# A change to a kernel

A Trainium2 kernel in raw Bass. Each change is traced through the code before it is run; then its result is given, and at the end why.

## The inputs

From the reference program:

~~~python
D_MODEL = 1024
BATCH = 1
SEQ = 256
DEPTH = 1
N_HEADS = 8
N_KV_HEADS = 2
HEAD_DIM = 64
WINDOW = 128
BLOCK = 128
ATTN_Q = N_HEADS * HEAD_DIM
ATTN_KV = N_KV_HEADS * HEAD_DIM
N_BUCKETS = 32
MAX_EXACT = N_BUCKETS // 2
MAX_DISTANCE = 128
GM_WIDTH = 512
GM_GROUPS = 4
GM_GROUP_DIM = GM_WIDTH // GM_GROUPS
GM_CHUNK = 128
IN_WIDTH = ATTN_Q + 2 * ATTN_KV + 2 * GM_WIDTH + 2 * D_MODEL
N_GROUPS = 4
EXPERTS_PER_GROUP = 8
N_EXPERTS = N_GROUPS * EXPERTS_PER_GROUP
TOP_K = 2
D_EXPERT = 512
MOE_BLOCK = 128
EPS = 1e-6
NEG = -1e30
DEPTH_2 = 2
CHUNK = 64
CONV_CH = 512
CONV_WIDTH = 3
GLA_HEADS = 4
GLA_DK = 64
GLA_DV = 128
GLA_KW = GLA_HEADS * GLA_DK
GLA_VW = GLA_HEADS * GLA_DV
GATE_RANK = 16
GATE_NORMALIZER = 16.0
GATE_LOG_MIN = -1.0
MIX_WIDTH = CONV_CH + GLA_VW
IN_WIDTH_2 = 3 * CONV_CH + 2 * GLA_KW + 2 * GLA_VW + GATE_RANK
D_FF = 2816
N_EXPERTS_2 = 8
D_FF_EXPERT = 2816
N_DENSE = (DEPTH_2 + 1) // 2
N_MOE = DEPTH_2 // 2
LN_EPS = 1e-5
RMS_EPS = 1e-6
def setup_inputs(seed=0):
    out = dict(first_inputs(seed))
    for name, value in second_inputs(seed + 1).items():
        if name != "x":
            out[name + "_2"] = value
    return out
def setup_inputs(seed=0):
    import zlib
    import numpy as np
    out = dict(_drawn_inputs(seed))
    spreads = {}
    factors = {'sinks': 4.456,
     'gm_ln_g': 3.038,
     'gm_ln_b': 2.764,
     'b_router_g': 8.0,
     'b_router_e': 3.885,
     'gk_b_2': 7.548,
     'gla_norm_w_2': 5.591}
    for name, (base, spread) in spreads.items():
        noise = np.random.default_rng([zlib.crc32(name.encode()), seed]).standard_normal(out[name].shape)
        drawn = base * np.exp(spread * noise) if base else spread * noise
        out[name] = jnp.asarray(drawn.astype(out[name].dtype))
    for name, factor in factors.items():
        out[name] = (out[name] * factor).astype(out[name].dtype)
    return out
~~~

## The kernel

This version passes the check below. Parts that the changes do not touch are left out, as marked.

~~~python
from contextlib import ExitStack
import math
import numpy as np
import concourse.bass as bass
from concourse import mybir
F32 = mybir.dt.float32
I32 = mybir.dt.int32
ALU = mybir.AluOpType
ACT = mybir.ActivationFunctionType
AX = mybir.AxisListType.X
P = 128
HALF = 64
D = 1024
KD = D // P
T = 256
TT = T // P
CH = 512
SLOTS = 6
# ... lines 19 to 25 stand in the diff
RMS_EPS = 1e-6
LN_EPS = 1e-5
# ... lines 28 to 41 left out
ADA_CHUNKS = 6 * D // CH
# ... lines 43 to 45 left out
GH, DK, DV, CK = 4, 64, 128, 64
# ... lines 47 to 50 left out
def bucket_starts():
    n = np.arange(1, 4 * MAX_DISTANCE)
    large = MAX_EXACT + (np.log(n.astype(np.float32) / np.float32(MAX_EXACT))
                         / np.float32(math.log(MAX_DISTANCE / MAX_EXACT))
                         * np.float32(BUCKETS - MAX_EXACT)).astype(np.int32)
    bucket = np.where(n < MAX_EXACT, n, np.minimum(large, BUCKETS - 1))
    return [float(n[np.argmax(bucket >= b)]) for b in range(1, BUCKETS)]
class Count:
    def __init__(self, sem):
        self.sem, self.n = sem, 0
class Ring:
# ... lines 62 to 68 left out
    def loop(self, n, body):
        base, loads = self.seq, list(self.loads)
# ... lines 71 to 77 left out
def build(nc, a, out):
    with ExitStack() as ctx:
        def sb(name, shape, dt=F32):
            return ctx.enter_context(nc.sbuf_tensor(name, shape, dt))
        def sem(name):
            return ctx.enter_context(nc.semaphore(name))
        ring = sb("ring", [P, SLOTS, SLOT])
        x = sb("x", [P, TT, D])
        hT = sb("hT", [P, KD, T])
        tok = sb("tok", [P, TT, D])
        gB = sb("gB", [P, 2, D])
        rowB = sb("rowB", [P, 2, D])
        arena = sb("arena", [P, 13824])
        ident = sb("ident", [P, P])
# ... lines 92 to 102 left out
        colC = sb("colC", [P, 7, KD])
        w_router = sb("w_router", [P, KD, 36])
# ... lines 105 to 112 stand in the diff
        rt = sb("rt", [P, 320])
        vecC = rt[0:7 * KD, 0:P]
# ... lines 115 to 122 left out
        band_mask = sb("band_mask", [P, 2, P])
# ... lines 124 to 127 left out
        def view(start, *shape):
            n = int(np.prod(shape))
            v = arena[:, start:start + n]
            if len(shape) == 2:
                v = v.rearrange("p (a b) -> p a b", a=shape[0])
            if len(shape) == 3:
                v = v.rearrange("p (a b c) -> p a b c", a=shape[0], b=shape[1])
            return v
        bias = view(0, HEADS, 384)
# ... lines 137 to 144 left out
        gaT = view(9728, KD, T)
        gbT = view(11776, KD, T)
# ... lines 147 to 160 stand in the diff
        vecB = arena[0:96, 13440:13568]
        cbT = view(0, 4, T)
# ... lines 163 to 192 left out
        ps = ctx.enter_context(nc.psum_tensor("ps", [P, 8, CH], F32))
        ring_full = [sem(f"ring_full{i}") for i in range(SLOTS)]
        ring_free = sem("ring_free")
        gate_piece = [sem(f"gate_piece{i}") for i in range(PIECES)]
        up_block = sem("up_block")
        down_piece = [sem(f"down_piece{i}") for i in range(PIECES)]
        tail_full = {n: sem(f"tail_{n}") for n in ("gate", "up", "down")}
        unit_free, tail_free = sem("unit_free"), sem("tail_free")
        v_full, v_free, a_full, a_free = sem("v_full"), sem("v_free"), sem("a_full"), sem("a_free")
        PH = [{n: sem(f"{n}_{ph}") for n in ("gate_full", "up_full", "silu_done", "hid_ready", "y_free", "y_full",
                                             "side_full", "side_free", "pick_ready")}
              for ph in ("moe1", "ffn", "moe2")]
        ada_step, ada_cols, cleared = (sem(s) for s in ("ada_step", "ada_cols", "cleared"))
        ada_full = [sem(f"ada_full{i}") for i in range(2)]
        got_x, got_vec, got_pos, got_spatial, got_router, got_rows = (
# ... lines 208 to 216 stand in the diff
                 "probs_ready", "pT_ready", "ya_ready", "yb_ready", "merged_ready", "rows_used",
                 "router_logits", "glow_ready", "gk_abs", "gk_exp1", "gk_ready", "gla_in", "gla_scores",
                 "states_ready", "o_normed", "mix_ready", "sink_ready", "dve_step", "layer_used", "x_ready", "mod_read", "scale_ready", "chosen_ready", "fits_ready", "x_normed", "conv_ready")
        S = {s: Count(sem(s)) for s in names}
        H = {s: c.sem for s, c in S.items()}
        silu_c, exps_done, sink_exp, gk_e, gk_l, router_exp = (
            sem(s) for s in ("silu_c", "exps_done", "sink_exp", "gk_e", "gk_l", "router_exp"))
# ... lines 224 to 234 left out
        down_w = slot(moe2_slot(2), CH // P, D)
        tail_gate_w = ring[:, moe2_slot(3), 0:KD * TAIL].rearrange("p (k n) -> p k n", k=KD)
# ... lines 237 to 245 stand in the diff
        @block.sync
        def _(sp):
            r = Ring()
            def load(parts):
                s, _, free = r.take(len(parts))
                if free is not None:
                    sp.wait_ge(ring_free, free)
                at = 0
                for src in parts:
                    kt, n = src.shape[1], src.shape[2]
                    sp.dma_start(ring[:, s, at:at + kt * n].rearrange("p (k n) -> p k n", k=kt), src)\
                      .then_inc(ring_full[s], 16)
                    at += kt * n
# ... lines 259 to 263 left out
            def load_at(at, i, j, src):
                s, _, free = at(i, j)
                kt, n = src.shape[1], src.shape[2]
                sp.wait_ge(ring_free, free)
                sp.dma_start(slot(s, kt, n), src).then_inc(ring_full[s], 16)
            def expert_cols(w, e, c0, n):
                return w[bass.ds(e, 1), :, c0:c0 + n].rearrange("o (k p) n -> p (o k) n", p=P)
            def expert_spans(w, e):
                return w[bass.ds(e, 1), :, :].rearrange("o (p k) n -> p (o k) n", p=P)
            def expert_rows(w, e, c0, n):
# ... lines 274 to 280 stand in the diff
            s, _, free = r.take(8)
            assert free is None
            for half in range(2):
                q_src = w[:, half * 256:half * 256 + 256].rearrange("(k p) (j d) -> p j k d", p=P, d=HD)
                for j in range(4):
                    sp.dma_start(slot(s, KD, CH)[:, :, j * P + half * HD:j * P + half * HD + HD], q_src[:, j])\
# ... lines 287 to 308 left out
            for layer in range(2):
# ... lines 310 to 313 left out
                if layer == 0:
                    def load_ffn_down(u):
                        src = a["ffn_w_down_2"][0][u * CH:u * CH + W2[u], :]
                        load([src.rearrange("(k p) n -> p k n", p=P)])
                    def load_chunk(c):
                        if c < 2:
                            sp.wait_ge(H["mix_ready"], 2)
                        else:
                            sp.wait_ge(ada_step, KD * (c - 1))
# ... lines 323 to 337 left out
            def load_unit(e, c0, waits):
                gate, up, down = expert_cols(wg, e, c0, CH), expert_cols(wu, e, c0, CH), expert_rows(wd, e, c0, CH)
                for p in range(PIECES):
                    sp.wait_ge(*waits(p))
                    sp.dma_start(gate_w[:, KP * p:KP * (p + 1), :], gate[:, KP * p:KP * (p + 1), :])\
                      .then_inc(gate_piece[p], 16)
                sp.wait_ge(*waits(PIECES))
# ... lines 345 to 347 left out
                for f in range(PIECES):
                    sp.wait_ge(*waits(PIECES + 1 + f))
                    sp.dma_start(down_w[:, f:f + 1, :], down[:, f:f + 1, :]).then_inc(down_piece[f], 16)
            def load_tail(e, waits):
                c0 = UNITS * CH
                sp.wait_ge(*waits[0])
                sp.dma_start(tail_gate_w, expert_cols(wg, e, c0, TAIL)).then_inc(tail_full["gate"], 16)
                sp.wait_ge(*waits[1])
                sp.dma_start(tail_up_w, expert_cols(wu, e, c0, TAIL)).then_inc(tail_full["up"], 16)
                sp.wait_ge(*waits[2])
                sp.dma_start(tail_down_w, expert_rows(wd, e, c0, TAIL)).then_inc(tail_full["down"], 16)
# ... lines 359 to 369 left out
            sp.wait_ge(H["x_ready"], 1)
            sp.dma_start(out[0].rearrange("(t p) d -> p t d", p=P), x[:, :, :]).then_inc(stored, 16)
            sp.wait_ge(stored, 16)
        @block.gpsimd
        def _(pool):
            n = [0]
            def const(ins, wait=True):
                n[0] += 1
# ... lines 378 to 383 stand in the diff
            const(pool.memset(ones[:, :], 1.0), wait=False)
            const(pool.memset(triu[:, :], 1.0))
            const(pool.affine_select(out=triu[:, :], in_=triu[:, :], compare_op=ALU.is_ge, fill=0.0, base=0,
                                     pattern=[[1, P]], channel_multiplier=-1))
            const(pool.memset(strict[:, :], 1.0))
            const(pool.affine_select(out=strict[:, :], in_=strict[:, :], compare_op=ALU.is_ge, fill=0.0, base=-1,
                                     pattern=[[1, P]], channel_multiplier=-1))
            pool.memset(stat[:, 117:118], 1.0).then_inc(first_consts, 1)
# ... lines 392 to 407 stand in the diff
            const(pool.affine_select(out=chunk_triu[:, :], in_=chunk_triu[:, :], compare_op=ALU.is_ge, fill=0.0,
                                     base=0, pattern=[[1, P]], channel_multiplier=-1))
            const(pool.memset(chunk_triu[0:CK, CK:P], 0.0))
            const(pool.memset(chunk_tril[:, :], 1.0))
            const(pool.affine_select(out=chunk_tril[:, :], in_=chunk_tril[:, :], compare_op=ALU.is_ge, fill=0.0,
                                     base=-1, pattern=[[-1, P]], channel_multiplier=1))
            const(pool.memset(chunk_tril[CK:P, 0:CK], 0.0))
            const(pool.iota(iota[:, :], [[1, SL]], base=0, channel_multiplier=0, allow_small_or_imprecise_dtypes=True))
            for i in range(8):
# ... lines 417 to 446 stand in the diff
                pool.wait_ge(H["hT_ready"], 2 + 4 * layer)
                pool.wait_ge(a_free, A_HT[layer])
# ... lines 449 to 453 left out
            def load_rows(n, one, two):
                pool.wait_ge(H["rows_used"], n)
                for i, v in enumerate((one, two)):
                    pool.dma_start(rowB[:, i, :], v.partition_broadcast(P)).then_inc(got_rows, 16)
# ... lines 458 to 464 left out
        def _(act):
            def load(dst, src, s):
                act.dma_start(dst, src, allow_slow_non_contiguous=True).then_inc(s, 16)
            load(vecA[0:48, :], a["b_ada"][0].rearrange("(r p) -> r p", p=P), got_vec)
            load(vecA[48:56, :], a["c"][0].rearrange("(r p) -> r p", p=P), got_vec)
            load(vecA[56:64, :], a["norm1_g"][0].rearrange("(r p) -> r p", p=P), got_vec)
            load(vecA[64:72, :], a["norm2_g"][0].rearrange("(r p) -> r p", p=P), got_vec)
            load(vecA[72:80, :], a["c_2"][0].rearrange("(r p) -> r p", p=P), got_vec)
            load(vecA[80:104, :], a["conv_w_2"].rearrange("l j (r p) -> (l j r) p", p=P), got_vec)
# ... lines 474 to 503 stand in the diff
                na[0] += 1
                return 4 + (na[0] - 1) % 4
            def transposed(shift):
                for t in range(TT):
                    bank = group()
                    for j in range(4):
                        ins = act.activation(hT[:, 4 + j, t * P:(t + 1) * P], ps[:, bank, j * P:(j + 1) * P],
                                             ACT.Identity, scale=scale_col[:, 4 + j:5 + j], bias=shift[:, 4 + j:5 + j])
                    ins.then_inc(a_free, 1)
            def sec(s, m=0):
                return modT[:, m, s * KD:(s + 1) * KD]
            def ada_copies(m, c0, c1):
# ... lines 516 to 524 stand in the diff
                               ACT.Gelu_apprx_tanh).then_inc(a_free, 1)
            for t in range(TT):
                bank = group()
                act.activation(gv[:, t, :], ps[:, bank, :], ACT.Gelu_apprx_tanh).then_inc(a_free, 1)
            for gate, c0 in ((gaT, 4), (gbT, 8)):
                for g in range(4):
# ... lines 531 to 533 left out
                    act.activation(gate[:, 2 * g:2 * g + 2, :], ps[:, bank, :].rearrange("p (a b) -> p a b", a=2),
                                   ACT.Sigmoid).then_inc(a_free, 1)
            ada_copies(1, 0, 4)
            for g in range(6):
# ... lines 538 to 540 left out
                for i in range(nh):
                    w = CH // nh
                    ins = act.activation(prob[:, g, i * w:(i + 1) * w], prob[:, g, i * w:(i + 1) * w], ACT.Exp,
                                         bias=stat[:, 16 + st + i:17 + st + i], accum_out=stat[:, 32 + st + i:33 + st + i])
# ... lines 545 to 582 left out
            def tokens(spans):
                for t in range(TT):
                    for half in range(2):
                        bank = group()
                        dst, src = h_tok[:, t, half * CH:(half + 1) * CH], ps[:, bank, :]
                        if spans:
                            q = CH // KD
                            dst = h_tok[:, t, :].rearrange("p (k q) -> p q k", k=KD)[:, half * q:(half + 1) * q, :]
                            src = src.rearrange("p (q k) -> p q k", k=KD)
# ... lines 592 to 602 left out
            for layer in range(2):
# ... lines 604 to 612 left out
                act.activation(enbT, ps[:, bank, :].rearrange("p (a b) -> p a b", a=2), ACT.Exp, scale=-1.0)\
                   .then_inc(a_free, 1)
                bank = group()
                act.activation(er, ps[:, bank, :].rearrange("p (a b) -> p a b", a=2), ACT.Exp).then_inc(a_free, 1)
                for t in range(TT):
                    bank = group()
                    act.activation(sg_tok[:, t, :], ps[:, bank, :], ACT.Silu).then_inc(a_free, 1)
# ... lines 620 to 635 left out
        def _(dve):
            nv, nf = [0], [0]
            def step(ins, name="dve_step", wait=True):
                c = S[name]
                c.n += 1
                ins.then_inc(c.sem, 1)
                if wait:
                    dve.wait_ge(c.sem, c.n)
                return ins
            def group():
                nf[0] += 1
                dve.wait_ge(v_full, nf[0])
                nv[0] += 1
                return (nv[0] - 1) % 4
            def freed(ins):
                ins.then_inc(v_free, 1)
            def freed_wait(ins):
                ins.then_inc(v_free, 1)
                dve.wait_ge(v_free, nv[0])
# ... lines 655 to 658 left out
            b = group()
            freed(dve.tensor_copy(colA[:, :], ps[:, b, 0:104]))
# ... lines 661 to 667 stand in the diff
            step(dve.tensor_scalar(lo_r, posrow, 65535, None, ALU.bitwise_and))
            ci = stat[:, 0:4].bitcast(I32)
# ... lines 670 to 674 left out
            for t, (lo, w) in enumerate(((0, P), (P, T))):
                step(dve.tensor_scalar(dist[:, lo:lo + w], posf[:, 2, 0:w], stat[:, 4 + t:5 + t], -65536.0,
# ... lines 677 to 684 stand in the diff
               .then_inc(quads_ready, 1)
            prev, cur = dist[:, P:2 * P], dist[:, 2 * P:3 * P]
            step(dve.tensor_tensor(prev, prev, strict[:, :], ALU.mult), wait=False)
            step(dve.scalar_tensor_tensor(out=cur, in0=strict[:, :], scalar=1.0, in1=cur, op0=ALU.subtract, op1=ALU.mult))
            dve.tensor_tensor(prev, prev, cur, ALU.subtract).then_inc(dist_ready, 1)
            dve.wait_ge(dist_ready, 1)
            for t in range(2):
                b = group()
                freed_wait(dve.tensor_tensor(wsT[:, 2 * t:2 * t + 2, :], ps[:, b, 0:256].rearrange("p (a b) -> p a b", a=2),
                                             triu[:, :].unsqueeze(1).to_broadcast([P, 2, P]), ALU.mult))
            def gates(m, one):
                for g in range(2):
# ... lines 697 to 721 stand in the diff
                v, bits, t = (newton[:, 8 * i:8 * i + n] for i in range(3))
                step(dve.tensor_scalar(v, src, mul, eps, ALU.mult, ALU.add))
# ... lines 724 to 738 left out
            def transposed(scale, shift):
                for t in range(TT):
                    b = group()
                    for k in range(4):
                        ins = dve.tensor_scalar(hT[:, k, t * P:(t + 1) * P], ps[:, b, k * P:(k + 1) * P],
                                                scale[:, k:k + 1], shift[:, k:k + 1], ALU.mult, ALU.add)
                    freed(ins)
                dve.wait_ge(v_free, nv[0])
# ... lines 747 to 768 stand in the diff
            b = group()
# ... lines 770 to 775 stand in the diff
                for t in range(TT):
                    step(dve.tensor_tensor(v[:, t, :], v[:, t, :], g, ALU.mult))
# ... lines 778 to 791 left out
            def layer_norm(w, v, eps, done="dve_step"):
# ... lines 793 to 797 left out
                step(dve.tensor_copy(stat[:, 80:82], stat[:, 108:112].rearrange("p (a b) -> p a b", b=2)[:, :, 1]))
                rstd(stat[:, 82:84], stat[:, 80:82], 1.0, eps)
# ... lines 800 to 806 stand in the diff
            for t in range(TT):
                ins = stats(gv, t, 0)
            step(ins)
            layer_norm(512, gv, RMS_EPS)
            affine(gv, rowB[:, 0, 0:512], rowB[:, 0, 512:1024])
# ... lines 812 to 818 stand in the diff
                b = group()
                step(dve.tensor_tensor(tok[:, t, 0:512].rearrange("p (a b) -> p a b", a=4), bank4(b), bsB[:, :, :], ALU.add))
                freed(dve.tensor_tensor(guT[:, :, t * P:(t + 1) * P], guT[:, :, t * P:(t + 1) * P],
                                        tok[:, t, 0:512].rearrange("p (a b) -> p a b", a=4), ALU.mult))
            dve.wait_ge(v_free, nv[0])
            step(dve.memset(stat[:, 125:126], 0.0), "yb_ready", wait=False)
# ... lines 825 to 837 stand in the diff
                h0 = 4 * g if g < 2 else 2 * (g - 2)
                st = h0 if g < 2 else 8 + h0
                bv = bias[:, h0:h0 + nh, 0:P] if g < 2 else bias[:, h0:h0 + nh, P:384]
                b = group()
                pg = prob[:, g, :].rearrange("p (a b) -> p a b", a=nh)
                freed_wait(dve.scalar_tensor_tensor(out=pg, in0=ps[:, b, :].rearrange("p (a b) -> p a b", a=nh),
# ... lines 844 to 853 left out
            dve.wait_ge(a_free, A_GB)
# ... lines 855 to 860 left out
            for g in range(6):
# ... lines 862 to 864 left out
                step(dve.tensor_tensor(pg, pg, stat[:, 32 + st:32 + st + nh].unsqueeze(2)
                                       .to_broadcast([P, nh, CH // nh]), ALU.mult), "probs_ready", wait=False)
            for g in range(6):
                b = group()
                freed_wait(dve.tensor_copy(pT[:, g, :], ps[:, b, :]))
                step(dve.memset(stat[:, 126:127], 0.0), "pT_ready", wait=False)
# ... lines 871 to 873 left out
            dve.wait_ge(v_free, nv[0])
            step(dve.memset(stat[:, 120:121], 0.0), "ya_ready", wait=False)
            ada_columns(1, 4, 5)
            for g in range(4):
                b = group()
                freed_wait(dve.tensor_tensor(gaT[:, 2 * g:2 * g + 2, :], gaT[:, 2 * g:2 * g + 2, :], bank2(b), ALU.mult))
# ... lines 880 to 883 left out
            def gated_sum(g, keep, cuts):
                for c0, c1 in cuts:
                    for t in range(TT):
                        b = group()
                        freed_wait(dve.tensor_tensor(tok[:, t, c0:c1], ps[:, b, 0:c1 - c0], gB[:, g, c0:c1], ALU.mult))
# ... lines 889 to 977 left out
            def ada_sums(c):
# ... lines 979 to 981 left out
                part = ada_part[:, c % 2, :]
                for k in range(KD):
                    src = ada_w[:, c % 2, k, :]
# ... lines 985 to 1150 left out
            for layer in range(2):
# ... lines 1152 to 1184 left out
                step(dve.scalar_tensor_tensor(out=q2T, in0=q2T, scalar=DK ** -0.5, in1=ebT, op0=ALU.mult, op1=ALU.mult),
                     wait=False)
# ... lines 1187 to 1221 left out
                for tap in range(3):
                    for c in range(4):
                        w = colA[:, 80 + layer * 12 + tap * 4 + c:81 + layer * 12 + tap * 4 + c]
                        src = zT[:, c, tap:tap + T]
# ... lines 1226 to 1310 left out
        def _(pe):
            r = Ring()
            nv, na = [0], [0]
            owed = [0]
            owed_to = [ring_free]
            def mm(*args, **kw):
                ins = pe.matmul(*args, **kw)
                if owed[0]:
                    ins.then_inc(owed_to[0], owed[0])
                    owed[0] = 0
                    return None
                return ins
# ... lines 1323 to 1332 left out
            def gv_():
                if nv[0] >= 4:
                    pe.wait_ge(v_free, nv[0] - 3)
                nv[0] += 1
                return (nv[0] - 1) % 4
            def ga_():
                if na[0] >= 4:
                    pe.wait_ge(a_free, na[0] - 3)
                na[0] += 1
                return 4 + (na[0] - 1) % 4
# ... lines 1343 to 1346 left out
            def transposes(src, n, rows_, bank, rid=P):
                for j in range(n):
                    last = tr(ps[0:P, bank, j * rows_:(j + 1) * rows_], src(j), ident[0:rid, 0:rid])
                return last
# ... lines 1351 to 1353 left out
            pe.transpose(ps[:, gv_(), 0:96], vecB, ident[0:96, 0:96]).then_inc(v_full, 1)
            pe.wait_ge(got_spatial, 32)
            for t in range(2):
                transposes(lambda j: prob[:, 0, (2 * t + j) * P:(2 * t + j + 1) * P], 2, P, gv_()).then_inc(v_full, 1)
            row_group = {}
            def ada_product(m, c):
                s = take()
                bank = ga_()
                for half in range(2):
                    for g in range(4):
                        k = 4 * half + g
                        last = mm(ps[32 * g:32 * g + 32, bank, :], csT[:, m, k:k + 1].to_broadcast([P, 32]),
                                  slot(s, KD, CH)[:, k, :], start=(half == 0), stop=(half == 1))
                last.then_inc(a_full, 1)
                free()
                row_group[m, c] = na[0]
            def ada_turn(m, c, bank, at):
                pe.wait_ge(a_free, row_group[m, c])
                for f in range(4):
                    for h in range(2):
                        lo = f * P + h * HALF
                        last = mm(ps[h * HALF:(h + 1) * HALF, bank, at + f:at + f + 1], ada_rows[m, c][:, lo:lo + HALF],
                                  quad_sum[:, :], start=True, stop=True)
                return last
            def gates(m):
                pe.wait_ge(H["gate_cols" if m else "mod_read"], m or 1)
                for s in (G1, G2):
                    for half in range(2):
# ... lines 1382 to 1386 left out
                        last.then_inc(v_full, 1)
# ... lines 1388 to 1394 left out
            def hT_ready(n):
                pe.wait_ge(H["hT_ready"], n)
                pe.wait_ge(a_free, na[0])
# ... lines 1398 to 1408 left out
            def h_rhs(k):
                return hT[:, k, :]
            def h_lhs(k, t):
# ... lines 1412 to 1426 stand in the diff
            s = take(8)
            for g in range(2):
                feature_major(slot(s, KD, CH), h_rhs, (2 * g, 2 * g + 1), gv_()).then_inc(v_full, 1)
            free()
            s = take()
            feature_major(slot(s, KD, T), h_rhs, (0,), gv_()).then_inc(v_full, 1)
            bank = gv_()
# ... lines 1434 to 1439 stand in the diff
            free()
            s = take()
            for t in range(TT):
                token_major(h_lhs, slot(s, KD, CH), t, 0, CH, ga_()).then_inc(a_full, 1)
            free()
            for part in range(2):
                turned = gv_()
                for c in range(2):
# ... lines 1448 to 1451 left out
                    for g in range(2):
                        feature_major(slot(s, KD, CH), h_rhs, (2 * g, 2 * g + 1), ga_()).then_inc(a_full, 1)
# ... lines 1454 to 1456 left out
                last.then_inc(v_full, 1)
# ... lines 1458 to 1460 left out
            for t in range(TT):
# ... lines 1462 to 1465 left out
                last.then_inc(v_full, 1)
            bank = gv_()
            ada_turn(1, 0, bank, 0)
            ada_turn(1, 1, bank, 4).then_inc(v_full, 1)
# ... lines 1470 to 1473 left out
            for g in range(6):
# ... lines 1475 to 1477 left out
                for i in range(nh):
                    hd = h0 + i
                    base, j = HD * (hd // GROUP_HEADS), hd % GROUP_HEADS
                    q0, keys = (0, P) if g < 2 else (P, T)
                    last = mm(ps[:, bank, i * keys:(i + 1) * keys], qT[base:base + HD, j, q0:q0 + P],
                                     kT[base:base + HD, 0:keys], start=True, stop=True)
                last.then_inc(v_full, 1)
            bank = gv_()
            ada_turn(1, 2, bank, 0)
            ada_turn(1, 3, bank, 4).then_inc(v_full, 1)
            pe.wait_ge(H["yb_ready"], 1)
            s = take()
            for g in range(4):
                feature_major(slot(s, 4, D), lambda k: guT[:, k, :], (2 * g, 2 * g + 1), gv_(), kt=4).then_inc(v_full, 1)
            free()
            ada_product(1, 4)
            for g in range(6):
                pe.wait_ge(H["probs_ready"], g + 1)
                transposes(lambda j: prob[:, g, j * P:(j + 1) * P], 4, P, gv_()).then_inc(v_full, 1)
            for blk in range(2):
                pe.wait_ge(H["pT_ready"], 2 + 4 * blk)
                bank = gv_()
                for hd in range(HEADS):
                    base, kv = HD * (hd % 2), hd // GROUP_HEADS
# ... lines 1502 to 1560 left out
            def ada_columns(c):
                pe.wait_ge(ada_step, KD * (c + 1))
                for f in range(4):
                    for h in range(2):
                        lo = f * P + h * HALF
                        last = mm(ps[h * HALF:(h + 1) * HALF, 6, 4 * c + f:4 * c + f + 1],
                                  ada_part[:, c % 2, lo:lo + HALF], ones[:, 0:1], start=True, stop=True)
                last.then_inc(ada_cols, 1)
# ... lines 1569 to 1813 left out
            for layer in range(2):
# ... lines 1815 to 1854 left out
                for par in range(2):
                    base, bank = DK * par, gv_()
# ... lines 1857 to 1874 left out
                for par in range(2):
                    base, bank = DK * par, gv_()
                    for t in range(TT):
                        for f in range(2):
                            at = (2 * t + f) * P
                            hd = 2 * f + par
# ... lines 1881 to 1976 left out
~~~

## The check

Each version is built for the chip and then run in the instruction-level simulator with its race detector on. The run must end, and the outputs must be finite and agree with the reference within bounds. A version can fail by a data race, a semaphore race, a deadlock, NaN or inf, wrong values, a read of memory that it has not written, or a refusal by the build. The simulator fills memory that was never written with NaN and refuses most reads of bytes that still belong to an earlier tile.

## Change 1, to the kernel above

~~~diff
--- before.py
+++ after.py
@@ -19,7 +19,7 @@
 SLOT = KD * CH
 FU = 256
 HEADS, HD, GROUP_HEADS = 8, 64, 4
-POOL_HEADS = (6, 7)
+QUAD = 4
 ATTN_SCALE = HD ** -0.5
 BUCKETS, MAX_EXACT, MAX_DISTANCE = 32, 16, 128
 NEG = -1e30
@@ -105,8 +105,11 @@
         b_router = sb("b_router", [P, 36])
         w_router2 = sb("w_router2", [P, KD, NE2])
         poscol = sb("poscol", [P, TT], I32)
-        relD = sb("relD", [P, BUCKETS * HEADS])
-        starts = sb("starts", [P, BUCKETS + 1])
+        rel = sb("rel", [P, 2, HEADS])
+        rel_step = sb("rel_step", [P, HEADS])
+        quad_mask = sb("quad_mask", [P, QUAD])
+        table = sb("table", [P, QUAD, HEADS])
+        starts = sb("starts", [P, BUCKETS])
         sinkB = sb("sinkB", [P, HEADS])
         stat = sb("stat", [P, 128])
         newton = sb("newton", [P, 24])
@@ -147,14 +150,13 @@
         dist = view(3584, 384)
         dist_lo = view(3968, 384)
         near = dist[:, 0:2 * P]
-        mask_v = view(3968, 2 * P)
-        mask_w = rowB[:, 1, 0:2 * P]
+        passed = view(6144, 8, CH)
+        reached = [gB[:, i // 2, i % 2 * CH:(i % 2 + 1) * CH] for i in range(4)] + \
+                  [hT[:, 2 * i:2 * i + 2, :].rearrange("p a b -> p (a b)") for i in range(4)]
         ada_rows = {(m, c): ada_row[:, :] if c % 2 == 0 else view(13312, CH) if (m, c) == (1, 11) else rowB[:, 1, CH:D]
                     for m in range(2) for c in range(ADA_CHUNKS)}
-        pool_add = (view(4352, 2 * P), view(4736, 2 * P))
         posf = view(10880, 4, T)
         posrow = view(11904, T).bitcast(I32)
-        relB = view(12160, BUCKETS * HEADS)
         wsT = view(5120, 4, P)
         bsB = view(5632, 4, P)
         vecA = arena[0:104, 13312:13440]
@@ -208,9 +210,10 @@
             sem(s) for s in ("got_x", "got_vec", "got_pos", "got_spatial", "got_router", "got_rows"))
         got_layer, got_gains = sem("got_layer"), sem("got_gains")
         stored = sem("stored")
-        consts_step, first_consts, bias_started, consts_ready = (
-            sem(s) for s in ("consts_step", "first_consts", "bias_started", "consts_ready"))
-        dist_ready, bias_pool, pool_step = sem("dist_ready"), sem("bias_pool"), sem("pool_step")
+        consts_step, first_consts, masks_ready, consts_ready = (
+            sem(s) for s in ("consts_step", "first_consts", "masks_ready", "consts_ready"))
+        rel_cleared, got_rel = sem("rel_cleared"), sem("got_rel")
+        dist_ready, table_ready, reached_ready = sem("dist_ready"), sem("table_ready"), sem("reached_ready")
         act_step = sem("act_step")
         quads_ready = sem("quads_ready")
         names = ("cols_ready", "gate_cols", "tokens_normed", "hT_ready", "qkv_ready", "vn_ready", "scores_ready",
@@ -237,9 +240,10 @@
         tail_up_w = ring[:, moe2_slot(3), KD * TAIL:2 * KD * TAIL].rearrange("p (k n) -> p k n", k=KD)
         tail_down_w = slot(moe2_slot(4), TAIL // P, D)
         C_IN2 = [(1536, 2048), (0, 512), (2048, 2560), (512, 1024), (1024, 1536), (2560, 3072)]
-        A_GV = 4 + 2 + 4
+        SPREAD_GROUP = [2 + i + (i >= 8) + (i >= 12) for i in range(16)]
+        A_GV = 4 + 2 + 4 + 16
         A_GB = A_GV + 2 * ADA_CHUNKS - 8
-        A_FIRST = 2 + 12 + 2 + 4 + 2 * ADA_CHUNKS
+        A_FIRST = 2 + 12 + 2 + 4 + 2 * ADA_CHUNKS + 16
         A_HT = [A_FIRST - 4 - 3, A_FIRST + 24]
         A_MIX = [A_FIRST + 12 * layer for layer in range(2)]
         W_OUT_CUTS = [(0, 512), (512, 1024)]
@@ -274,7 +278,7 @@
                 return w[bass.ds(e, 1), c0:c0 + n, :].rearrange("o (k p) n -> p (o k) n", p=P)
             load_chunks(a["w_ada"][0], 0, 1)
             sp.wait_ge(got_vec, 112)
-            sp.wait_ge(got_pos, 64)
+            sp.wait_ge(got_pos, 48)
             sp.wait_ge(got_spatial, 32)
             load_chunks(a["w_ada"][0], 1, 4)
             w = a["w_in"][0]
@@ -378,6 +382,7 @@
                 ins.then_inc(consts_step, 1)
                 if wait:
                     pool.wait_ge(consts_step, n[0])
+            pool.memset(rel[:, :, :], 0.0).then_inc(rel_cleared, 1)
             const(pool.memset(ident[:, :], 0.0))
             const(pool.affine_select(out=ident[:, :], in_=ident[:, :], compare_op=ALU.not_equal, fill=1.0, base=0,
                                      pattern=[[-1, P]], channel_multiplier=1), wait=False)
@@ -392,16 +397,18 @@
             const(pool.iota(starts[:, 0:MAX_EXACT], [[1, MAX_EXACT]], base=0, channel_multiplier=0,
                             allow_small_or_imprecise_dtypes=True))
             const(pool.memset(starts[:, 0:1], -3e38), wait=False)
-            for b, s in enumerate(bucket_starts()[MAX_EXACT - 1:] + [3e38]):
+            for b, s in enumerate(bucket_starts()[MAX_EXACT - 1:]):
                 const(pool.memset(starts[:, b + MAX_EXACT:b + MAX_EXACT + 1], s), wait=False)
-            const(pool.memset(bias[:, :, :], 0.0), wait=False)
+            const(pool.memset(quad_mask[:, :], 0.0))
+            for g in range(QUAD):
+                const(pool.memset(quad_mask[BUCKETS * g:BUCKETS * (g + 1), g:g + 1], 1.0))
             const(pool.memset(band_mask[:, :, :], 0.0))
             for part, (sign, base) in enumerate(((-1, 0), (1, -1))):
                 const(pool.affine_select(out=band_mask[:, part, :], in_=band_mask[:, part, :],
                                          compare_op=ALU.is_ge, fill=NEG, base=base,
                                          pattern=[[sign, P]], channel_multiplier=-sign), wait=False)
             pool.wait_ge(consts_step, n[0])
-            pool.memset(stat[:, 118:119], 1.0).then_inc(bias_started, 1)
+            pool.memset(stat[:, 118:119], 1.0).then_inc(masks_ready, 1)
             pool.dma_start(rowB[:, 0, 0:512], a["gm_ln_g"][0].partition_broadcast(P)).then_inc(got_rows, 16)
             pool.dma_start(rowB[:, 0, 512:1024], a["gm_ln_b"][0].partition_broadcast(P)).then_inc(got_rows, 16)
             const(pool.memset(chunk_triu[:, :], 1.0))
@@ -417,30 +424,6 @@
                 const(pool.memset(rev[:, i:i + 1], float(8 - i)), wait=False)
             pool.wait_ge(consts_step, n[0])
             pool.memset(stat[:, 127:128], 1.0).then_inc(consts_ready, 1)
-            pool.wait_ge(dist_ready, 1)
-            k = 0
-            for b in range(BUCKETS):
-                for i, h in enumerate(POOL_HEADS):
-                    ins = pool.tensor_scalar(pool_add[i], near, starts[:, b:b + 1],
-                                             relD[:, b * HEADS + h:b * HEADS + h + 1], ALU.is_ge, ALU.mult)
-                ins.then_inc(pool_step, 1)
-                k += 1
-                pool.wait_ge(pool_step, k)
-                for i, h in enumerate(POOL_HEADS):
-                    ins = pool.tensor_tensor(bias[:, h, 0:2 * P], bias[:, h, 0:2 * P], pool_add[i], ALU.add)
-                ins.then_inc(pool_step, 1)
-                k += 1
-                pool.wait_ge(pool_step, k)
-            for h in POOL_HEADS:
-                ins = pool.tensor_tensor(bias[:, h, 2 * P:3 * P], bias[:, h, P:2 * P], band_mask[:, 0, :], ALU.add)
-            ins.then_inc(pool_step, 1)
-            pool.wait_ge(pool_step, k + 1)
-            for h in POOL_HEADS:
-                ins = pool.tensor_tensor(bias[:, h, 0:2 * P].rearrange("p (a b) -> p a b", a=2),
-                                         bias[:, h, 0:2 * P].rearrange("p (a b) -> p a b", a=2), band_mask[:, :, :], ALU.add)
-            ins.then_inc(pool_step, 1)
-            pool.wait_ge(pool_step, k + 2)
-            pool.memset(stat[:, 119:120], 0.0).then_inc(bias_pool, 1)
             pool.wait_ge(H["rows_used"], 1)
             pool.dma_start(rowB[:, 0, :], a["final_g"].partition_broadcast(P)).then_inc(got_rows, 16)
             def clear(layer):
@@ -474,30 +457,24 @@
             load(vecB, a["ada_b_2"].rearrange("l (r p) -> (l r) p", p=P), got_vec)
             load(posrow, a["positions"][0].partition_broadcast(P), got_pos)
             load(poscol[:, :], a["positions"][0].rearrange("(t p) -> p t", p=P), got_pos)
-            load(relB, a["rel_bias"].rearrange("b h -> (b h)").partition_broadcast(P), got_pos)
             load(sinkB[:, :], a["sinks"][0].partition_broadcast(P), got_pos)
             ws = prob[:, 0, :].rearrange("p (g s) -> p g s", g=4)
             load(ws, a["gm_w_s"][0].rearrange("g t s -> t g s"), got_spatial)
             load(bsB[:, :, :], a["gm_b_s"][0].rearrange("g t -> (g t)").partition_broadcast(P)
                  .rearrange("p (g t) -> p g t", g=4), got_spatial)
+            act.wait_ge(rel_cleared, 1)
+            for g in range(QUAD):
+                load(rel[BUCKETS * g:BUCKETS * (g + 1), 0, :], a["rel_bias"], got_rel)
+                load(rel[BUCKETS * g + 1:BUCKETS * (g + 1), 1, :], a["rel_bias"][0:BUCKETS - 1, :], got_rel)
             load(x[:, :, :], a["x"][0].rearrange("(t p) d -> p t d", p=P), got_x)
             act.wait_ge(H["cols_ready"], 1)
             act.activation(csT[:, 0, :], colA[:, 48:56], ACT.Silu)
             act.activation(csT[:, 1, :], colA[:, 72:80], ACT.Silu).then_inc(silu_c, 1)
-            for i, v in enumerate((a["final_g"], a["ln1_g_2"][0], a["ln1_b_2"][0], a["ln2_g_2"][0], a["ln2_b_2"][0],
-                                   a["ln1_g_2"][1], a["ln1_b_2"][1])):
-                load(vecC[i * KD:(i + 1) * KD, :], v.rearrange("(r p) -> r p", p=P), got_gains)
-            load(w_router[:, :, 0:4], a["w_router_g"][0].rearrange("(k p) n -> p k n", p=P), got_router)
-            load(w_router[:, :, 4:36], a["w_router_e"][0].rearrange("(k p) n -> p k n", p=P), got_router)
-            load(w_router2[:, :, :], a["router_w_2"][0].rearrange("(k p) n -> p k n", p=P), got_router)
-            load(b_router[:, 0:4], a["b_router_g"][0].partition_broadcast(P), got_router)
-            load(b_router[:, 4:36], a["b_router_e"][0].partition_broadcast(P), got_router)
             def load_layer(layer):
                 load(gkw2[:, :], a["gk_w2_2"][layer], got_layer)
                 load(glow_w[:, :, :], chunk_k(a["w_in_2"][layer], 3072, 3088), got_layer)
                 load(gkbB[:, :], a["gk_b_2"][layer].partition_broadcast(P), got_layer)
                 load(glnB[:, :], a["gla_norm_w_2"][layer].partition_broadcast(P), got_layer)
-            load_layer(0)
             na = [0]
             def group():
                 act.wait_ge(a_full, na[0] + 1)
@@ -516,9 +493,28 @@
                 for c in range(c0, c1):
                     bank = group()
                     act.activation(ada_rows[m, c], ps[:, bank, :], ACT.Copy).then_inc(a_free, 1)
-            ada_copies(0, 0, 4)
+            def passed_copies(lo, hi):
+                for i in range(lo, hi):
+                    bank = group()
+                    act.activation(passed[:, i % 8, :], ps[:, bank, :], ACT.Copy).then_inc(a_free, 1)
+            ada_copies(0, 0, 1)
+            passed_copies(0, 8)
+            ada_copies(0, 1, 2)
+            passed_copies(8, 12)
+            ada_copies(0, 2, 3)
+            passed_copies(12, 16)
+            ada_copies(0, 3, 4)
             act.wait_ge(H["scale_ready"], 1)
             transposed(sec(SH1))
+            for i, v in enumerate((a["final_g"], a["ln1_g_2"][0], a["ln1_b_2"][0], a["ln2_g_2"][0], a["ln2_b_2"][0],
+                                   a["ln1_g_2"][1], a["ln1_b_2"][1])):
+                load(vecC[i * KD:(i + 1) * KD, :], v.rearrange("(r p) -> r p", p=P), got_gains)
+            load(w_router[:, :, 0:4], a["w_router_g"][0].rearrange("(k p) n -> p k n", p=P), got_router)
+            load(w_router[:, :, 4:36], a["w_router_e"][0].rearrange("(k p) n -> p k n", p=P), got_router)
+            load(w_router2[:, :, :], a["router_w_2"][0].rearrange("(k p) n -> p k n", p=P), got_router)
+            load(b_router[:, 0:4], a["b_router_g"][0].partition_broadcast(P), got_router)
+            load(b_router[:, 4:36], a["b_router_e"][0].partition_broadcast(P), got_router)
+            load_layer(0)
             for g in range(2):
                 bank = group()
                 act.activation(guT[:, 2 * g:2 * g + 2, :], ps[:, bank, :].rearrange("p (a b) -> p a b", a=2),
@@ -661,7 +657,7 @@
             b = group()
             freed_wait(dve.tensor_copy(colB[:, :], ps[:, b, 0:96]))
             step(dve.tensor_copy(stat[:, 120:121], colA[:, 0:1]), "cols_ready")
-            dve.wait_ge(got_pos, 64)
+            dve.wait_ge(got_pos, 48)
             posi = posf[:, 0:2, :].bitcast(I32)
             hi_r, lo_r = posi[:, 0, :], posi[:, 1, :]
             step(dve.tensor_scalar(hi_r, posrow, 16, None, ALU.arith_shift_right))
@@ -677,8 +673,6 @@
                                        ALU.subtract, ALU.mult))
                 step(dve.tensor_scalar(dist_lo[:, lo:lo + w], posf[:, 3, 0:w], stat[:, 6 + t:7 + t], -1.0,
                                        ALU.subtract, ALU.mult))
-            step(dve.tensor_copy(relD[:, 0:HEADS], relB[:, 0:HEADS]), wait=False)
-            step(dve.tensor_tensor(relD[:, HEADS:], relB[:, HEADS:], relB[:, 0:(BUCKETS - 1) * HEADS], ALU.subtract))
             step(dve.tensor_tensor(dist, dist, dist_lo, ALU.add))
             dve.wait_ge(first_consts, 1)
             dve.tensor_reduce(quad_sum[:, :], ident[:, :].rearrange("p (a b) -> p a b", b=32)[:, :, 0], AX, ALU.add)\
@@ -697,25 +691,31 @@
                     for half in range(2):
                         b = group()
                         freed_wait(dve.tensor_scalar(gB[:, g, half * CH:(half + 1) * CH], ps[:, b, :], one, None, ALU.add))
-            def relative_bias(lo, hi):
-                base = S["dve_step"].n
-                def mask(bk, m):
-                    dve.tensor_scalar(m, near, starts[:, bass.ds(bk, 1)], None, ALU.is_ge).then_inc(H["dve_step"], 1)
-                dve.tensor_scalar(mask_v, near, starts[:, lo:lo + 1], None, ALU.is_ge).then_inc(H["dve_step"], 1)
-                base += 1
-                with dve.Fori(0, (hi - lo) // 2) as r_:
-                    for i in range(2):
-                        bk = r_ * 2 + (lo + i)
-                        m, other = ((mask_v, mask_w), (mask_w, mask_v))[i % 2]
-                        dve.wait_ge(H["dve_step"], r_ * 4 + (base + 2 * i))
-                        mask(bk + 1, other)
-                        for hd in range(6):
-                            ins = dve.scalar_tensor_tensor(
-                                out=bias[:, hd, 0:2 * P], in0=m, scalar=relD[:, bass.ds(bk * HEADS + hd, 1)],
-                                in1=bias[:, hd, 0:2 * P], op0=ALU.mult, op1=ALU.add)
-                        ins.then_inc(H["dve_step"], 1)
-                S["dve_step"].n = base + 2 * (hi - lo)
-                dve.wait_ge(H["dve_step"], S["dve_step"].n)
+            def bucket_table():
+                dve.wait_ge(got_rel, 16 * 2 * QUAD)
+                step(dve.tensor_tensor(rel_step[:, :], rel[:, 0, :], rel[:, 1, :], ALU.subtract))
+                dve.tensor_tensor(table[:, :, :], rel_step[:, :].unsqueeze(1).to_broadcast([P, QUAD, HEADS]),
+                                  quad_mask[:, :].unsqueeze(2).to_broadcast([P, QUAD, HEADS]), ALU.mult)\
+                   .then_inc(table_ready, 1)
+            def compare(lo, hi):
+                keys = CH // BUCKETS
+                for i in range(lo, hi):
+                    if i >= 8:
+                        dve.wait_ge(a_full, SPREAD_GROUP[i - 8])
+                    dve.tensor_tensor(reached[i % 8].rearrange("p (k b) -> p k b", b=BUCKETS),
+                                      near[:, i * keys:(i + 1) * keys].unsqueeze(2).to_broadcast([P, keys, BUCKETS]),
+                                      starts[:, :].unsqueeze(1).to_broadcast([P, keys, BUCKETS]), ALU.is_ge)\
+                       .then_inc(reached_ready, 1)
+            def masked_bias(i):
+                b = group()
+                blk, c = i // 2, CH // HEADS * (i % 2)
+                src = ps[:, b, :].rearrange("p (j h) -> p h j", h=HEADS)
+                n = CH // HEADS
+                for part in ((0,) if blk == 0 else (1, 0)):
+                    at = blk * (2 - part) * P + c
+                    ins = dve.tensor_tensor(bias[:, :, at:at + n], src, band_mask[:, part:part + 1, c:c + n]
+                                            .to_broadcast([P, HEADS, n]), ALU.add)
+                freed(ins)
             rows_got = 0
             def rstd(dst, src, mul, eps):
                 n = src.shape[1]
@@ -747,22 +747,26 @@
                 step(dve.memset(stat[:, 122:123], 0.0), "hT_ready", wait=False)
             def sec(s, m=0):
                 return modT[:, m, s * KD:(s + 1) * KD]
+            dve.wait_ge(masks_ready, 1)
+            compare(0, 8)
+            bucket_table()
             dve.wait_ge(got_x, 16)
             step(rms(tok), "tokens_normed", wait=False)
-            dve.wait_ge(bias_started, 1)
-            dve.wait_ge(consts_ready, 1)
-            relative_bias(0, 2)
+            masked_bias(0)
+            compare(8, 16)
+            masked_bias(1)
             def ada_columns(m, c0, c1):
                 b = group()
                 freed(dve.tensor_tensor(modT[:, m, 4 * c0:4 * c1], ps[:, b, 0:4 * (c1 - c0)],
                                         (colA, colB)[m][:, 4 * c0:4 * c1], ALU.add))
-            ada_columns(0, 0, 4)
-            b = group()
-            freed_wait(dve.tensor_copy(colC[:, :, :], ps[:, b, 0:7 * KD].rearrange("p (a b) -> p a b", a=7)))
+            ada_columns(0, 0, 2)
+            masked_bias(2)
+            masked_bias(3)
+            ada_columns(0, 2, 4)
+            dve.wait_ge(v_free, nv[0])
             step(dve.scalar_tensor_tensor(out=scale_col[:, :], in0=sec(SC1), scalar=1.0, in1=colA[:, 56:64],
                                           op0=ALU.add, op1=ALU.mult), "scale_ready")
             transposed(scale_col, sec(SH1))
-            relative_bias(2, 6)
             for g in range(2):
                 b = group()
                 freed(dve.tensor_copy(qT[:, 2 * g:2 * g + 2, :], bank2(b)))
@@ -770,6 +774,8 @@
             freed(dve.tensor_copy(kT, ps[:, b, 0:T]))
             b = group()
             freed(dve.tensor_copy(v_tok, ps[:, b, 0:T].rearrange("p (a b) -> p a b", a=2)))
+            b = group()
+            freed(dve.tensor_copy(colC[:, :, :], ps[:, b, 0:7 * KD].rearrange("p (a b) -> p a b", a=7)))
             dve.wait_ge(v_free, nv[0])
             step(dve.memset(stat[:, 123:124], 0.0), "qkv_ready", wait=False)
             def affine(v, g, b):
@@ -800,7 +806,6 @@
                 for t in range(TT):
                     step(dve.tensor_scalar(v[:, t, :], v[:, t, :], stat[:, 108 + 2 * t:109 + 2 * t],
                                            stat[:, 82 + t:83 + t], ALU.subtract, ALU.mult), done, wait=t == TT - 1)
-            relative_bias(6, 12)
             dve.wait_ge(a_free, A_GV)
             rows_got += 32
             dve.wait_ge(got_rows, rows_got)
@@ -812,7 +817,6 @@
             step(dve.memset(stat[:, 124:125], 0.0), "vn_ready")
             step(dve.memset(stat[:, 121:122], 0.0), "rows_used")
             ada_columns(0, 4, 8)
-            relative_bias(12, BUCKETS)
             ada_columns(0, 8, ADA_CHUNKS)
             dve.wait_ge(got_spatial, 32)
             for t in range(TT):
@@ -825,13 +829,7 @@
             ada_columns(1, 0, 2)
             dve.wait_ge(v_free, nv[0])
             step(dve.memset(stat[:, 122:123], 0.0), "mod_read", wait=False)
-            step(dve.tensor_tensor(bias[:, 0:6, 2 * P:3 * P], bias[:, 0:6, P:2 * P],
-                                   band_mask[:, 0:1, :].to_broadcast([P, 6, P]), ALU.add))
-            step(dve.tensor_tensor(bias[:, 0:6, 0:2 * P], bias[:, 0:6, 0:2 * P],
-                                   band_mask[:, :, :].rearrange("p a b -> p (a b)").unsqueeze(1).to_broadcast([P, 6, 2 * P]),
-                                   ALU.add))
             gates(0, 0.0)
-            dve.wait_ge(bias_pool, 1)
             for g in range(6):
                 nh = 4 if g < 2 else 2
                 w = CH // nh
@@ -1412,15 +1410,39 @@
                 return hT[:, k, t * P:(t + 1) * P]
             pe.wait_ge(silu_c, 1)
             pe.wait_ge(quads_ready, 1)
+            def spread(lo, hi):
+                for i in range(lo, hi):
+                    pe.wait_ge(reached_ready, i + 1)
+                    transposes(lambda j: reached[i % 8][:, j * P:(j + 1) * P], 4, P, ga_()).then_inc(a_full, 1)
+                    assert na[0] == SPREAD_GROUP[i]
+            def look_up(i):
+                pe.wait_ge(a_free, SPREAD_GROUP[4 * i + 3])
+                bank = gv_()
+                for j in range(4 * 4):
+                    for half in range(2):
+                        at = (j % 4) * P + half * HALF
+                        last = mm(ps[half * HALF:(half + 1) * HALF, bank, j * QUAD * HEADS:(j + 1) * QUAD * HEADS],
+                                  passed[:, (4 * i + j // 4) % 8, at:at + HALF], table[:, :, :], start=True, stop=True)
+                last.then_inc(v_full, 1)
+            ada_product(0, 0)
+            spread(0, 8)
+            pe.wait_ge(table_ready, 1)
+            look_up(0)
+            ada_product(0, 1)
+            spread(8, 12)
+            look_up(1)
             bank = gv_()
-            ada_product(0, 0)
-            for c in range(1, 4):
-                ada_product(0, c)
-                ada_turn(0, c - 1, bank, 4 * c - 4)
-            ada_turn(0, 3, bank, 12).then_inc(v_full, 1)
+            ada_turn(0, 0, bank, 0)
+            ada_turn(0, 1, bank, 4).then_inc(v_full, 1)
+            ada_product(0, 2)
+            spread(12, 16)
+            look_up(2)
+            look_up(3)
+            ada_product(0, 3)
+            bank = gv_()
+            ada_turn(0, 2, bank, 0)
+            ada_turn(0, 3, bank, 4).then_inc(v_full, 1)
             pe.wait_ge(consts_ready, 1)
-            pe.wait_ge(got_gains, 112)
-            pe.transpose(ps[:, gv_(), 0:7 * KD], vecC, ident[0:7 * KD, 0:7 * KD]).then_inc(v_full, 1)
             pe.wait_ge(H["tokens_normed"], 1)
             token_transposes(tok)
             hT_ready(1)
@@ -1434,6 +1456,8 @@
             token_major(h_lhs, slot(s, KD, T), 0, P, T, bank)
             token_major(h_lhs, slot(s, KD, T), 1, P, T, bank, at=P).then_inc(v_full, 1)
             free()
+            pe.wait_ge(got_gains, 112)
+            pe.transpose(ps[:, gv_(), 0:7 * KD], vecC, ident[0:7 * KD, 0:7 * KD]).then_inc(v_full, 1)
             s = take()
             for g in range(2):
                 feature_major(slot(s, KD, CH), h_rhs, (2 * g, 2 * g + 1), ga_()).then_inc(a_full, 1)
~~~

### Trace

1. Hunks in order.
   - `POOL_HEADS` gives way to `QUAD`; `relD` gives way to `rel`, `rel_step`, `quad_mask` and `table`; `starts` shrinks from 33 to 32 columns.
   - `passed` takes arena 6144..10240; `reached` takes four halves of `gB` and four pairs of `hT`.
   - New semaphores are `masks_ready`, `rel_cleared`, `got_rel`, `table_ready` and `reached_ready`. `SPREAD_GROUP` is new, and `A_GV` and `A_FIRST` grow by 16.
   - SP waits for `got_pos` 48.
   - Pool clears `rel`, builds `quad_mask`, and loses the bias memset and its bias loop.
   - ACT loads `rel`, adds 16 `passed` copies, and moves the gains, router and layer loads later.
   - DVE gets `bucket_table`, `compare` and `masked_bias`; `relative_bias` goes; the colC copy moves.
   - PE gets `spread` and `look_up`; the vecC transpose moves.

2. Arithmetic of the new method. `keys` is 512/32 = 16, and 16 compares cover 256 columns of `near`. A 128-column transpose holds 4 keys by 32 buckets, so the partition is 32q+b. `table[p,q,h]` is `rel_step[p,h]` where p lies in quad q, else 0. The product at column `j*32 + q*8 + h` sums the steps of all buckets reached for key 4j+q. Sixteen j values fill 512 columns, and the two halves fill partitions 0..63 and 64..127. Row b of `rel[:,1]` is `rel_bias[b-1]`, and row 0 of each quad is zero, so the sum telescopes to the bias row. `bucket_starts()[15:]` has 16 entries, filling columns 16..31. The values agree with the old accumulation.

3. Placement by `masked_bias`. i=0 and i=1 write columns 0..63 and 64..127 with mask part 0. i=2 has blk 1: part 1 goes to 128..191, part 0 to 256..319. i=3 writes 192..255 and 320..383. All 384 columns of all 8 heads are written, so the removed memset leaves no hole. The mask per block is as in the removed DVE adds.

4. Group counts on `a_full`. `ada_product(0, 0)` makes na 1. Spreads 0..7 give 2..9, against `2 + i`. Product 1 gives 10; spread 8 gives 11 = 2+8+1, spread 11 gives 14. Product 2 gives 15; spread 12 gives 16 = 2+12+2, spread 15 gives 19. Product 3 gives 20. The assertion holds, and ACT's order (1, 8, 1, 4, 1, 4, 1 copies) is the same. `A_GV` is 20 + 2 + 4 = 26, as written.

5. Can `reached` be rewritten too early? For i=8, DVE waits `a_full` at `SPREAD_GROUP[0]` = 2, which PE raises on the last transpose reading buffer 0; for i=15 it waits for 9. Matmuls complete in program order by the Trainium skill's TensorE page, so the count stands for all four transposes.

6. Can `passed` be rewritten too early? Copy 8 overwrites slot 0, read by `look_up(0)`. PE issues `look_up(0)` before `spread(8, 12)`, so the `a_full` for copy 8 comes after those reads. Copy 12 overwrites slot 4, and `look_up(1)` stands before `spread(12, 16)`. In the other direction `pe.wait_ge(a_free, SPREAD_GROUP[4 * i + 3])` gives 5, 9, 14, 19, the last copy of each quartet. `look_up(2)` reads slots 0..3, `look_up(3)` reads 4..7.

7. Other tenants of those bytes. `passed` ends at 10240, below `posf` at 10880; `wsT` and `bsB` end at 6144. `gaT` starts at 9728, but ACT writes it after all the copies, and its `group()` follows PE's lookups. The addresses of `qT`, `kT`, `guT`, `gv` and `prob` are left out. If `prob` lay there, its early content is read by PE transposes issued before `spread`; if `qT` does, DVE writes it after `masked_bias(3)`. Both are ordered. `hT` is filled by `transposed` only on groups that PE issues after `spread(12, 16)`; `gB` is next written by `gates`, on DVE itself after a later PE group. Whether the omitted body of `rms` touches `hT` or `gB` cannot be seen.

8. Vector groups on PE: `look_up(0)`, `look_up(1)`, turns 0 and 1, `look_up(2)`, `look_up(3)`, turns 2 and 3, tokens, q, q, k, v, vecC. DVE takes `masked_bias` 0 and 1, `ada_columns(0, 0, 2)`, `masked_bias` 2 and 3, `ada_columns(0, 2, 4)`, `transposed`, two q, kT, v_tok, colC. These match one for one.

9. Is there a cycle of waits? PE's `spread(8)` needs DVE's compare 8, which follows `masked_bias(0)`, which needs `look_up(0)`. That needs spreads 0..3 copied and `table_ready`; `bucket_table` precedes `masked_bias(0)`. `got_rel` needs 8 loads × 16 = 128 = `16 * 2 * QUAD`, and those wait only for Pool's first memset. `tokens_normed` needs `got_x`, issued before ACT's first group. SP's `got_pos` 48 is posrow, poscol and sinkB. After that `masked_bias(1)` waits for spreads 8..11, already compared. No cycle appears.

10. The `ada_rows` reuse. Even chunks share `ada_row`: turn 0 stands before `ada_product(0, 2)`, turn 1 before `ada_product(0, 3)`. The copies of 2 and 3 therefore follow the reads.

11. Removed waits. DVE no longer waits for `consts_ready`; PE does before `token_transposes(tok)`, and DVE takes that group before any later use of `iota` or the chunk masks. `starts`, `quad_mask` and `band_mask` are complete before `masks_ready`, since Pool waits for every `consts_step`. `near` is closed by `dve.wait_ge(dist_ready, 1)`. Bias visibility to the scores is closed by `dve.wait_ge(v_free, nv[0])` before scale_ready. Removing `bias_pool` leaves no Pool writer of bias.

12. The moved loads. ACT issues vecC after `transposed`; PE waits for `got_gains` 112 = 7×16, and no ACT step before the load depends on that transpose. A ring release pending after `free()` is carried by a later `mm` or transpose; in `spread` four transposes, in `look_up` 32 matmuls, so the last handle is not the one consumed, whatever the omitted `tr` does.

13. Legality. Partition starts 0, 32, 64, 96 for the Pool memsets; starts 1, 33 and so on occur only in DMAs. Matmul outputs start at partition 0 or 64, 64 wide. Each uses `start=True` with nothing accumulating across instructions, so clearing the bank's bits costs nothing. `masked_bias` has one PSUM input. One form not seen elsewhere in print is the moving operand `table[:, :, :]` as [128, 4, 8] against a flat 32-column output: 32 elements each side; the Trainium skill states no rule against it, so a builder shape check is a residual doubt. SBUF falls, since 256 columns of `relD` go and 60 arrive.

14. Weighing. No fault follows from the printed lines. The riskiest new access is ACT's reuse of `passed` by copy 8, closed by PE issuing `look_up(0)` before `spread(8, 12)`. What remains is hidden scratch in `rms` and the 3-D moving operand. The forecast is a pass.

Verdict before the run: it passes the check (chance of passing: 82 in 100).

### Result

The version passed the check. It also gave the right result on a Trainium2 chip.

## Why change 1 passed

A near version failed with a data race:

~~~text
RaceCondition: Serialization hazard (Pool instruction with Q7 core 0 writing SBUF partitions 32-47 then Pool instruction with Q7 core 2 writing SBUF partitions 32-47): the earlier instruction is Pool instruction #35 and engine Pool is only synchronized with Pool instructions through #33 when the current instruction issues; two Q7 cores both reading, or both writing, the same 16 SBUF partitions at the same time can corrupt data and hang the Pool engine (seen on trn2 hardware). Make the Pool engine wait for the earlier instruction's completion before it issues the current one.
Earlier instruction:
[cut]
~~~

From that version to this one:

~~~diff
--- before.py
+++ after.py
@@ -402,5 +402,5 @@
             const(pool.memset(quad_mask[:, :], 0.0))
             for g in range(QUAD):
-                const(pool.memset(quad_mask[BUCKETS * g:BUCKETS * (g + 1), g:g + 1], 1.0), wait=False)
+                const(pool.memset(quad_mask[BUCKETS * g:BUCKETS * (g + 1), g:g + 1], 1.0))
             const(pool.memset(band_mask[:, :, :], 0.0))
             for part, (sign, base) in enumerate(((-1, 0), (1, -1))):
~~~

The easiest place to break is Pool's `quad_mask` setup. Each `pool.memset(quad_mask[BUCKETS * g:BUCKETS * (g + 1), g:g + 1], 1.0)` covers 32 partitions, from start 0, 32, 64 or 96. In a Pool compute instruction the Q7 cores are counted from the operand's start partition, so for g=1 core 0 writes partitions 32-47. In a memset over all partitions, core 2 writes them. The rule comes from the message: two Q7 cores must not write the same 16 partitions at once. The Trainium skill's GPSIMD page supports it: consecutive Pool instructions are no barrier between cores.

The near version gave these memsets `wait=False`. Its message has core 0 and then core 2 writing 32-47, with Pool synchronized only through #33 and the earlier write being #35. The later instruction is cut; it is likely `const(pool.memset(band_mask[:, :, :], 0.0))`, the next write over all partitions, with #35 likely the g=1 memset.

Here `const` keeps its default, so `pool.wait_ge(consts_step, n[0])` follows each memset and all four are complete before `band_mask` is touched. The waited `quad_mask[:, :]` zeroing likewise precedes the first. The simulator run passed, and the chip separately gave the right result.

The trace in hindsight. The pass rests on steps 4 to 6, 8 and 9: the counts recompute (`SPREAD_GROUP` gives 2, 9, 11, 14, 16 and 19; `A_GV` is 26; `got_rel` is 128). The trace did not close the Q7 core hazard: step 13 lists the starts 0, 32, 64, 96 only for legality, and step 11 uses the `consts_step` waits for DVE's reads, not for Pool against Pool. The pass shows that the build takes `table[:, :, :]` as moving operand and that no race arose from scratch in `rms`. Step 7 (`rms`, `prob`, `qT`) and step 12 (`tr`) rested partly on left-out lines.

To carry over. When a change adds Pool memsets that start at partition 32, 64 or 96, map the Q7 cores from each start and check for a completion wait between them and neighbouring Pool instructions that reach the same partitions through other cores.
